# A change to a kernel

A Trainium2 kernel in raw Bass. Each change is traced through the code before it is run; then its result is given, and at the end why.

## The inputs

From the reference program:

~~~python
D_MODEL = 1024
BATCH = 1
SEQ = 128
DEPTH = 2
DEC_BATCH = 1
DEC_SEQ = 512
PAST_LEN = 128
GRID_W = 64
EPS = 1e-6
ML_HEADS = 4
ML_DIM = 64
ML_WIDTH = ML_HEADS * ML_DIM
ML_CHUNK = 128
CM_GROUPS = 4
CM_DIM = 64
CM_WIDTH = CM_GROUPS * CM_DIM
CM_CHUNK = 128
MLA_HEADS = 8
MLA_NOPE = 64
MLA_ROPE = 32
MLA_V = 64
MLA_Q_RANK = 256
MLA_KV_RANK = 256
MLA_WIDTH = MLA_HEADS * MLA_V
MLA_QBLOCK = 128
ROPE_AXIS = MLA_ROPE // 2
ROPE_THETA = 10000.0
MIX_WIDTH = ML_WIDTH + CM_WIDTH + MLA_WIDTH
IN_SPLITS = (ML_WIDTH, ML_WIDTH, ML_WIDTH, ML_WIDTH, ML_HEADS, ML_HEADS, ML_HEADS, ML_HEADS, CM_WIDTH, CM_WIDTH, MLA_Q_RANK, MLA_KV_RANK, MLA_ROPE)
IN_COLS = 4 * ML_WIDTH + 4 * ML_HEADS + 2 * CM_WIDTH + MLA_Q_RANK + MLA_KV_RANK + MLA_ROPE
PEER_HEADS = 8
PEER_NKEYS = 128
PEER_EXPERTS = PEER_NKEYS * PEER_NKEYS
PEER_DKEY = 256
PEER_TOPK = 16
PEER_TOKBLOCK = 128
kernel_name = 'hybrid_mlstm_sgu_mla_peer_diffusion_step'
~~~

The reference program's inputs, by name, type and shape:

~~~text
x_prompt: float32 [1, 128, 1024]
x_sample: float32 [1, 512, 1024]
c: float32 [1, 1024]
cache_mla_ckv: float32 [1, 2, 128, 256]
cache_mla_krope: float32 [1, 2, 128, 32]
state_mlstm_C: float32 [1, 2, 2, 4, 64, 64]
state_mlstm_n: float32 [1, 2, 2, 4, 64]
state_mlstm_m: float32 [1, 2, 2, 4]
c_ctx: float32 [1024]
norm1_g: float32 [2, 1024]
ada_w: float32 [2, 1024, 6144]
ada_b: float32 [2, 6144]
w_in: float32 [2, 1024, 2096]
mlstm_gate_b: float32 [2, 16]
cm_norm_g: float32 [2, 256]
cm_ws: float32 [2, 4, 128, 128]
cm_b: float32 [2, 4, 128]
mla_q_norm_g: float32 [2, 256]
mla_w_uq: float32 [2, 256, 768]
mla_kv_norm_g: float32 [2, 256]
mla_w_ukv: float32 [2, 256, 1024]
w_out: float32 [2, 1024, 1024]
norm2_g: float32 [2, 1024]
peer_w_q: float32 [2, 1024, 2048]
peer_subkeys: float32 [2, 2, 128, 128]
peer_u: float32 [2, 16384, 1024]
peer_v: float32 [2, 16384, 1024]
final_g: float32 [1024]
~~~

## The kernel

This version passes the check below. Parts that the changes do not touch are left out, as marked.

~~~python
import math
from contextlib import ExitStack
import numpy as np
import concourse.bass as bass
from concourse import mybir
F32 = mybir.dt.float32
F32R = mybir.dt.float32r
BF16 = mybir.dt.bfloat16
U32 = mybir.dt.uint32
ALU = mybir.AluOpType
ACT = mybir.ActivationFunctionType
AX = mybir.AxisListType
P = 128
D = 1024
# ... lines 15 to 30 left out
NKEYS = 128
# ... lines 32 to 35 left out
GB = 64
# ... lines 37 to 40 left out
TD = T - TG
NB = TD // GB
# ... lines 43 to 46 left out
BODIES = NKEYS // BODY
EXPERTS = NKEYS * NKEYS
# ... lines 49 to 59 left out
    def sem(self, name):
        if self.cleared:
            return self.cleared.pop()
        s = self.nc.alloc_semaphore(name)
        self.sems.append(s)
        return s
# ... lines 66 to 72 left out
def build_program(nc, a, o):
    K = Counts(nc)
# ... lines 75 to 90 left out
    gates_dram = nc.dram_tensor("gates_dram", [NB, P, NKEYS * GB], F32, kind="Internal").ap()
    def normalise(act, dve, pe, which, n, first=lambda: None, between=lambda t: None):
        sh, sc = 2 * which, 2 * which + 1
        xn, places = n["x_n"], n["places"]
        if act is not None:
            def high(t):
                act.wait_ge(n["ta"], t + 1)
                act.wait_ge(n["td"], t + 1)
                act.activation(n["hi"](t), n["whole"](t), ACT.Copy).then_inc(n["hs"], 1)
# ... lines 100 to 112 left out
        if dve is not None:
# ... lines 114 to 121 left out
            def low(t):
                dve.wait_ge(n["hs"], t + 1)
                dve.tensor_tensor(n["lo"](t), n["whole"](t), n["hi"](t), ALU.subtract).then_inc(n["ls"], 1)
# ... lines 125 to 152 left out
    def squares(act, sem, done, t, junk):
        act.activation(junk, x[:, t, :], ACT.Square, accum_out=ss[:, t:t + 1]).then_inc(sem, 1)
        act.wait_ge(sem, done + 1)
# ... lines 156 to 224 left out
    skT, y_gated = place(24576, ("skT", [P, 2, NKEYS], F32), ("y_gated", [P, 2, 256], F32))
# ... lines 226 to 236 left out
    topi, rest1, rest, cand = place(
        115040, ("topi", [P, NT, RH, 2, TOP], U32), ("rest1", [P, NT, NKEYS], F32), ("rest", [P, NT, NCAND], F32),
# ... lines 239 to 243 left out
    gmat, = place(88608, ("gmat", [P, 2, NKEYS, GB], F32))
    stage, hot1, hot2 = place(154656, ("stage", [P, 3, 2 * GB], F32), ("hot1", [P, HOTS, 4, NKEYS], F32),
                              ("hot2", [P, HOTS, 4, NKEYS], F32))
    iota, = place(178720, ("iota", [P, NKEYS], F32))
    v_first, = place(24576, ("v_first", [P, D], F32))
    y, v_rest = place(88608, ("y", [P, GT, D], F32), ("v_rest", [P, 3, D], F32))
    gt, v_hi, v_lo, a_hi, a_lo, dots, dots_now, u_hi = place(
        121376, ("gt", [P, 2, NB, 4, GB], F32), ("v_hi", [P, 2, D], F32R), ("v_lo", [P, 2, D], F32R),
# ... lines 252 to 268 left out
    FIRST = (0, 1, 2, 4, 8, 12, 2 * KD)
    first_mod = dict(slot=[K.sem(f"first_slot{i}") for i in range(len(FIRST) - 1)], used=K.sem("first_used"))
    with nc.Block() as block:
        @block.sync
        def _(sp):
            sp.dma_start(c_rows[:, :, :], a["c"].partition_broadcast(P)).then_inc(c_load0, 16)
            for i in range(len(FIRST) - 1):
                lo, hi = FIRST[i], FIRST[i + 1]
                sp.dma_start(first_ring[:, lo:hi, :], a["ada"][DEPTH - 1, 4 * KD + lo:4 * KD + hi].rearrange("j p d -> p j d")
# ... lines 278 to 312 left out
    K.cleared = list(K.sems)
# ... lines 314 to 327 left out
    n1 = dict(tp=K.sem("n1_psum"), ta=K.sem("n1_act"), td=K.sem("n1_dve"), rt=K.sem("n1_root"),
              xn=K.sem("n1_xn"), x_n=xn, hs=K.sem("n1_hi_ready"), ls=K.sem("n1_lo_ready"), hi=lambda t: n1_hi[:, :, t * P:(t + 1) * P], lo=lambda t: n1_lo[:, :, t * P:(t + 1) * P],
# ... lines 330 to 333 left out
    def project(l):
        def done(c):
            return NT * (c + 1) if c < CMQ else NT * CMQ + 4 * (c - CMQ + 1)
        with nc.Block() as block:
# ... lines 338 to 396 left out
            def _(act):
                def high_w(c):
                    if c >= 1:
                        act.wait_ge(w_slot[c % 2], 16 * ((c + 1) // 2))
                    if c >= 2:
                        act.wait_ge(proj_psum, done(c - 2))
# ... lines 403 to 543 left out
    def mix_and_retrieve(l):
# ... lines 545 to 560 left out
        with nc.Block() as block:
# ... lines 562 to 608 left out
            def _(pe):
# ... lines 610 to 658 left out
                def lead(n):
                    s, d, t = place_of(n)
                    span = slice(t * P, (t + 1) * P)
# ... lines 662 to 668 left out
                def middle(n):
                    s, d, t = place_of(n)
                    span = slice(t * P, (t + 1) * P)
                    pe.wait_ge(w_exp, n + 1)
                    for m in range(H):
                        hp, hh = m // 2, m % 2
                        part = slice(hp * HD, (hp + 1) * HD)
# ... lines 676 to 681 left out
                def back(n):
                    s, d, t = place_of(n)
                    span = slice(t * P, (t + 1) * P)
# ... lines 685 to 702 left out
                    for m in range(H):
                        hp, hh = m // 2, m % 2
                        h = hh * 2 + hp
                        part = slice(hp * HD, (hp + 1) * HD)
# ... lines 707 to 729 left out
                def scores(n):
                    h, t = units[n]
                    lo, hi, _ = keys(t)
# ... lines 733 to 738 left out
                    mid = min(hi, lo + 512)
                    ins = pe.matmul(ps[:, b, 0:mid - lo], q, kT[0:QK, h, lo:mid], start=True, stop=True)
                    if hi > mid:
                        ins = pe.matmul(ps[:, b + 1, 0:hi - mid], q, kT[0:QK, h, mid:hi], start=True, stop=True)
# ... lines 743 to 913 left out
            def _(act):
# ... lines 915 to 956 left out
                def exponentials(n):
                    h, t = units[n]
                    lo, hi, _ = keys(t)
# ... lines 960 to 963 left out
                    act.activation(prob[:, n % 2, 0:hi - lo],
                                   ps[:, b:b + 2, :].rearrange("p a b -> p (a b)")[:, 0:hi - lo], ACT.Exp,
                                   bias=amax[:, n % 4, 1:2], scale=SCALE, accum_out=amax[:, n % 4, 2:3]).then_inc(p_ready, 1)
                weights(0)
                for g in range(AH // 2):
                    b = 2 * (g % 2)
                    act.wait_ge(k_psum, g + 1)
                    for i in range(2):
                        part = slice(i * HD, (i + 1) * HD)
# ... lines 973 to 1120 left out
            def _(dve):
# ... lines 1122 to 1148 left out
                fwd, bwd_rows = slice(0, H), slice(32, 32 + H)
                for lo, hi in ((0, P), (P, T)):
                    dve.tensor_tensor_scan(r_b[fwd, lo:hi], one_col[fwd, :].to_broadcast([H, hi - lo]), r_f[fwd, lo:hi], 0.0, ALU.mult, ALU.add)
                    rv = slice(hi - 1, lo - 1 if lo else None, -1)
                    link(dve.tensor_tensor_scan(r_b[bwd_rows, rv], one_col[bwd_rows, :].to_broadcast([H, hi - lo]), r_f[bwd_rows, rv], 0.0,
                                                ALU.mult, ALU.add))
                link(dve.tensor_tensor(rowq[:, R_A, :], r_i[:, :], r_b[:, :], ALU.subtract))
                for lo, hi in ((0, P), (P, T)):
                    rv = slice(hi - 1, lo - 1 if lo else None, -1)
                    dve.tensor_tensor_scan(r_u[fwd, lo:hi], rowq[fwd, R_A, lo:hi], rowq[fwd, R_A, lo:hi],
                                           m0[fwd, 0:1] if lo else 0.0, ALU.max, ALU.max)
                    link(dve.tensor_tensor_scan(r_u[bwd_rows, rv], rowq[bwd_rows, R_A, rv], rowq[bwd_rows, R_A, rv],
                                                m0[bwd_rows, 0:1] if lo else 0.0, ALU.max, ALU.max))
# ... lines 1162 to 1178 left out
                for g in range(H):
                    span = slice(g * HD, (g + 1) * HD)
# ... lines 1181 to 1212 left out
                def taken(n):
# ... lines 1214 to 1219 left out
                    if s < NT - 1:
                        to = 5 if s == 0 else s + 1
                        for m in range(H):
                            hp, hh = m // 2, m % 2
                            h = hh * 2 + hp
                            part = slice(hp * HD, (hp + 1) * HD)
# ... lines 1226 to 1245 left out
                def maxima(n):
                    h, t = units[n]
                    lo, hi, _ = keys(t)
# ... lines 1249 to 1252 left out
                    link(dve.tensor_reduce(amax[:, n % 4, 0:1],
                                           ps[:, b:b + 2, :].rearrange("p a b -> p (a b)")[:, 0:hi - lo], AX.X, ALU.max))
# ... lines 1255 to 1308 left out
                def mixed_in(n):
                    c, t = out_order[n]
                    span = slice(c * 256, (c + 1) * 256)
# ... lines 1312 to 1399 left out
                                     pos12[:, :, :, :].rearrange("p n t (h s) -> p (n t) s h", **by_rank)))
                eighth, fourth, whole, start = (posw[:, n, :, :] for n in range(4))
                i_at, j_at = posf[:, 0, :, :], posf[:, 1, :, :]
                link(dve.tensor_scalar(eighth, eighth, -1.0, 0.0, ALU.add, ALU.max))
                link(dve.scalar_tensor_tensor(fourth, fourth, -6.0, eighth, ALU.add, ALU.max))
                link(dve.scalar_tensor_tensor(i_at, whole, -48.0, fourth, ALU.add, ALU.max))
                dve.tensor_scalar(eighth, i_at, 8.0, 8.0, ALU.mult, ALU.add)
                link(dve.tensor_scalar(fourth, i_at, 4.0, 24.0, ALU.mult, ALU.add))
                link(dve.scalar_tensor_tensor(eighth, i_at, 16.0, eighth, ALU.mult, ALU.min))
                link(dve.scalar_tensor_tensor(fourth, i_at, 48.0, fourth, ALU.add, ALU.min))
                link(dve.tensor_tensor(start, eighth, fourth, ALU.min))
                link(dve.tensor_tensor(j_at, whole, start, ALU.subtract))
                dve.wait_ge(gate_exp, RH)
                link(dve.tensor_reduce(gsum[:, 0, :, :].rearrange("p t h -> p (t h)"),
                                       best[:, :, :, :].rearrange("p t h s -> p (t h) s"), AX.X, ALU.add))
                dve.reciprocal(gsum[:, 1, :, :], gsum[:, 0, :, :]).then_inc(gate_sums, 1)
                flat = posf[:, :, :, :].rearrange("p a t s -> p (a t) s")
                for r in range(TOP):
                    dve.tensor_scalar(hot[:, r, :, :], flat, float(r), None, ALU.is_equal).then_inc(hot_ready, 1)
                dve.wait_ge(topf_ready, 2 * RH)
                for r in range(TOP):
                    spots = hot[:, r, :, :].rearrange("p n (s h) -> p n s h", h=RH)
                    dve.wait_ge(hot_ready, r + 1)
                    dve.tensor_tensor(spots, spots, topf[:, :, :, r, :].rearrange("p a t h -> p (a t) h").unsqueeze(2).to_broadcast([P, 2 * NT, TOP, RH]),
                                      ALU.mult).then_inc(hot_times, 1)
                dve.wait_ge(d_load, 48)
                dve.wait_ge(picked, 1)
                dve.tensor_scalar(chosen[:, :, :], ps[:, 3, 0:TG].rearrange("p (t s) -> p t s", t=GT), base[:, 0:1], None, ALU.add)
    def h_part(hl, g):
        return ((hg_hi, hg_lo) if g == 0 else (hd_hi, hd_lo))[hl]
    def h_tile(hl, t):
        if t < GT:
            return h_part(hl, 0)[:, :, t * P:(t + 1) * P]
        return h_part(hl, 1)[:, :, (t - GT) * P:(t - GT + 1) * P]
    def whole2(t):
        return norm2[:, t % 2, :].rearrange("p (k s) -> p k s", k=KD)
    out_order = [(c, t) for c in range(2) for t in range(NT)] + [
        (2, 0), (2, 1), (2, 2), (3, 0), (3, 1), (2, 3), (3, 2), (2, 4), (3, 3), (3, 4)]
    queries = [(0, 0), (1, 0), (0, 1), (1, 1)] + [(j, half) for j in range(2, 2 * RH) for half in range(2)]
    def query_at(j, half):
        return queries.index((j, half))
    d_load = K.sem("d_load")
    n2_psum = K.sem("n2_psum")
    n2_act = K.sem("n2_act")
    n2_dve = K.sem("n2_dve")
    n2_root = K.sem("n2_root")
    n2_xn = K.sem("n2_xn")
    hi_ready = K.sem("hi_ready")
    lo_ready = K.sem("lo_ready")
    pq_psum = K.sem("pq_psum")
    wq_high = K.sem("wq_high")
    wq_split = K.sem("wq_split")
    pq_taken = K.sem("pq_taken")
    sc_psum = K.sem("sc_psum")
    sc_taken = K.sem("sc_taken")
    d_chain = K.sem("d_chain")
    gate_in = K.sem("gate_in")
    gate_exp = K.sem("gate_exp")
    gate_done = K.sem("gate_done")
    top_step = K.sem("top_step")
    cand_ready = K.sem("cand_ready")
    pairs_done = K.sem("pairs_done")
    pool_chain = K.sem("pool_chain")
    topf_ready = K.sem("topf_ready")
    gate_sums = K.sem("gate_sums")
    shares_psum = K.sem("shares_psum")
    hot_ready = K.sem("hot_ready")
    hot_times = K.sem("hot_times")
    picked = K.sem("picked")
    rows_psum = K.sem("rows_psum")
    rows_back = K.sem("rows_back")
    e_load = K.sem("e_load")
    u_in = [K.sem(f"u_in{i}") for i in range(4)]
    row_in = [K.sem(f"row_in{i}") for i in range(RING)]
    staged = K.sem("staged")
    hots_ready = K.sem("hots_ready")
    hots_pool = K.sem("hots_pool")
    hots_act = K.sem("hots_act")
    far = K.sem("far")
    pool_quads = K.sem("pool_quads")
# ... lines 1480 to 1492 stand in the diff
        with nc.Block() as block:
            @block.sync
            def _(sp):
                for j in range(4):
                    sp.dma_start(u_raw[:, j, :, :], a["u"][l, j]).then_inc(u_in[j], 16)
                def store(i, b):
# ... lines 1499 to 1515 stand in the diff
                    store(i, 0)
                    store(i, 1)
                store(turns - 1, 0)
                store(turns - 1, 1)
            @block.vector
            def _(dve):
                dve.wait_ge(e_load, 16)
                dve.sem_inc(staged, 1)
                with dve.Fori(0, turns) as i:
                    dve.tensor_copy(stage[:, :, :], slots[:, :, bass.ds(i * (2 * GB), 2 * GB)]).then_inc(staged, 1)
                    dve.wait_ge(staged, i + 2)
                    for q in range(2 * quads):
                        s = q % HOTS
                        dve.wait_ge(hots_used, i * (2 * quads) + q + 1)
                        for r in range(4):
                            n = q * 4 + r
                            if r == 0:
                                dve.tensor_scalar(hot2[:, s, r, :], iota[:, :], stage[:, 1, n:n + 1], None, ALU.is_equal)
                            ins = dve.tensor_scalar(hot1[:, s, r, :], iota[:, :], stage[:, 0, n:n + 1], stage[:, 2, n:n + 1],
                                                    ALU.is_equal, ALU.mult)
                        ins.then_inc(hots_ready, 1)
                    dve.wait_ge(hots_ready, i * (2 * quads) + 2 * quads)
                    dve.wait_ge(hots_pool, i * (2 * quads) + 2 * quads)
                    dve.wait_ge(hots_act, i * (2 * quads) + 2 * quads)
            @block.gpsimd
            def _(pool):
                for s in mixer_sems:
                    pool.sem_clear(s)
                pool.wait_ge(e_load, 16)
                with pool.Fori(0, turns) as i:
                    pool.wait_ge(staged, i + 2)
                    for q in range(2 * quads):
                        pool.wait_ge(hots_used, i * (2 * quads) + q + 1)
                        pool.sem_inc(pool_quads, 1)
                        for r in range(1, 3):
                            n = q * 4 + r
                            ins = pool.tensor_scalar(hot2[:, q % HOTS, r, :], iota[:, :], stage[:, 1, n:n + 1], None, ALU.is_equal)
                        ins.then_inc(hots_pool, 1)
                for n in range(PER):
                    gather(pool, n)
            @block.tensor
            def _(pe):
                pe.sem_inc(hots_used, HOTS)
                with pe.Fori(0, turns) as i:
                    for q in range(2 * quads):
                        s = q % HOTS
                        pe.wait_ge(hots_ready, i * (2 * quads) + q + 1)
                        pe.wait_ge(hots_pool, i * (2 * quads) + q + 1)
                        pe.wait_ge(hots_act, i * (2 * quads) + q + 1)
                        pe.wait_ge(gm_taken, i * (2 * quads) + q + 1)
                        for r in range(4):
                            ins = pe.matmul(ps[:, q % 8, r * P:(r + 1) * P], hot2[:, s, r, :], hot1[:, s, r, :], start=True, stop=True)
                        ins.then_inc(hots_used, 1)
                pe.wait_ge(gm_taken, turns * 2 * quads + 1)
                for _ in range(4):
                    pe.matmul(ps[:, 0, :], hot2[:, 0, 0, :], hot1[:, 0, :, :].rearrange("p a b -> p (a b)"), start=True, stop=True)
            @block.scalar
            def _(act):
                act.sem_inc(gm_taken, 8)
                act.sem_inc(gm_stored[0], 16)
                act.sem_inc(gm_stored[1], 16)
                act.wait_ge(e_load, 16)
                with act.Fori(0, turns) as i:
                    def gather(n):
                        b, q = n // quads, n % quads
                        if q == 0:
                            act.wait_ge(gm_stored[b], i * 16 + 16)
                        act.wait_ge(hots_used, i * (2 * quads) + n + 1 + HOTS)
                        act.activation(gmat[:, 1 - b, :, q * 4:(q + 1) * 4], ps[:, n % 8, :].rearrange("p (t k) -> p k t", t=4),
                                       ACT.Copy).then_inc(gm_taken, 1)
                    act.wait_ge(staged, i + 2)
                    for q in range(2 * quads):
                        row = hot2[:, q % HOTS, 3, :]
                        act.wait_ge(hots_used, i * (2 * quads) + q + 1)
                        act.activation(row, iota[:, :], ACT.Square, bias=stage[:, 1, q * 4 + 3:q * 4 + 4], scale=-1.0).then_inc(far, 1)
                        if q >= 2:
                            gather(q - 2)
                        act.wait_ge(far, i * (2 * quads) + q + 1)
                        act.activation(row, row, ACT.Relu, bias=one_col[:, 0:1], scale=-1.0).then_inc(hots_act, 1)
                    gather(2 * quads - 2)
                    gather(2 * quads - 1)
    K.cleared = list(mixer_sems)
    v_in = [K.sem(f"v_in{i}") for i in range(4)]
    g_in = [K.sem(f"g_in{i}") for i in range(2)]
    u_high = K.sem("u_high")
    u_split = K.sem("u_split")
    v_high = K.sem("v_high")
    v_split = K.sem("v_split")
    hid_psum = K.sem("hid_psum")
    hid_act = K.sem("hid_act")
    gated = K.sem("gated")
    a_high = K.sem("a_high")
    a_ready = K.sem("a_ready")
    out_psum = K.sem("out_psum")
    row_used = K.sem("row_used")
    dots_done = K.sem("dots_done")
    dots_act = K.sem("dots_act")
    weights_now = K.sem("weights_now")
    f_chain = K.sem("f_chain")
    x_done = K.sem("x_done")
    f_squares = K.sem("f_squares")
    out_tile = K.sem("out_tile")
    w_first = K.sem("w_first")
    late_sems = u_in + row_in + gm_stored + [g_load] + [
        s for s in mixer_sems if s not in K.cleared] + K.sems[K.sems.index(gm_stored[1]) + 1:]
    early_sems = [s for s in K.sems if s not in late_sems and s not in mixer_sems]
    rested_sems = [s for s in late_sems if s not in row_in and s is not g_load]
    DOT_BODIES = BODIES // 2
    DOTS = GT * SLOTS
    def v_raw(b):
        return v_first[:, :] if b % 4 == 0 else v_rest[:, b % 4 - 1, :]
    def experts(l):
        with nc.Block() as block:
            @block.sync
            def _(sp):
                def load_u(g, b):
                    sp.wait_ge(u_split, g * BODY + b - 3)
                    sp.dma_start(u_raw[:, b % 4, :, :], a["u"][l, g * BODY + b]).then_inc(u_in[b % 4], 16)
                def load_v(g, b):
                    if b >= 4 or not isinstance(g, int):
                        sp.wait_ge(v_split, g * BODY + b - 3)
                    sp.dma_start(v_raw(b), a["v"][l, g * BODY + b]).then_inc(v_in[b % 4], 16)
                def load_g(g, q):
                    sp.wait_ge(gated, g * BODY + 4 * q - 4)
                    sp.dma_start(gt[:, q % 2, :, :, :].rearrange("p b k t -> p b (k t)"),
                                 gates_dram[:, :, bass.ds((g * BODY + 4 * q) * GB, 4 * GB)].rearrange("b p n -> p b n")
                                 ).then_inc(g_in[q % 2], 16)
                def body(g, last=False):
                    for b in range(BODY):
                        if not last or b < 4:
                            load_u(g, b + 4)
# ... lines 1647 to 1655 stand in the diff
                body(BODIES - 1, last=True)
                sp.wait_ge(hid_psum, NKEYS + 2)
                sp.dma_start(w_raw[0], a["w_first"][l]).then_inc(w_first, 16)
                sp.wait_ge(w_first, 16)
            @block.tensor
            def _(pe):
                pe.sem_inc(hid_psum, 2)
                pe.sem_inc(out_psum, 4)
                def hidden(g, b):
                    pe.wait_ge(u_split, g * BODY + b + 1)
                    if not isinstance(g, int) or g * BODY + b >= 2:
                        pe.wait_ge(a_ready, g * BODY + b - 1)
                    for k in range(KD):
                        for n, (wl, hl) in enumerate(PASSES):
                            ins = pe.matmul(ps[:, b % 2, 0:TD], (u_hi, u_lo)[wl][:, b % 2, k, :], (hd_hi, hd_lo)[hl][:, k, :],
                                            start=(k == 0 and n == 0), stop=(k == KD - 1 and n == 2))
                    ins.then_inc(hid_psum, 1)
                def outputs(g, b, first=False, last=False):
                    pe.wait_ge(v_split, g * BODY + b + 1)
                    pe.wait_ge(a_ready, g * BODY + b + 1)
                    for t in range(NT - GT):
                        for n, (al, vl) in enumerate(PASSES):
                            for half in range(2):
                                ins = pe.matmul(ps[:, 2 + 2 * t + half, :], (a_hi, a_lo)[al][:, b % 4, t * P:(t + 1) * P],
                                                (v_hi, v_lo)[vl][:, b % 2, half * 512:(half + 1) * 512],
                                                start=(first and n == 0), stop=(last and n == 2))
                        if last:
                            ins.then_inc(out_tile, 1)
                    if not last:
                        ins.then_inc(out_psum, 1)
                def body(g, first=False, last=False):
                    for b in range(BODY):
                        if not last or b < BODY - 2:
                            hidden(g, b + 2)
                        outputs(g, b, first=first and b == 0, last=last and b == BODY - 1)
                for k in range(KD):
                    pe.matmul(ps[:, 7, 0:TD], hd_hi[:, 0, 0:P], hd_hi[:, k, :], start=True, stop=True)
                hidden(0, 0)
                hidden(0, 1)
                body(0, first=True)
                with pe.Fori(1, BODIES - 1) as i:
                    body(i)
                body(BODIES - 1, last=True)
            @block.scalar
            def _(act):
                def high_u(g, b):
                    act.wait_ge(u_in[b % 4], g * 32 + b // 4 * 16 + 16)
                    act.wait_ge(hid_psum, g * BODY + b + 1)
                    act.activation(u_hi[:, b % 2, :, :], u_raw[:, b % 4, :, :], ACT.Copy).then_inc(u_high, 1)
                def high_v(g, b):
                    act.wait_ge(v_in[b % 4], g * 32 + b // 4 * 16 + 16)
                    act.wait_ge(out_psum, g * BODY + b + 3)
                    act.activation(v_hi[:, b % 2, :], v_raw(b), ACT.Copy).then_inc(v_high, 1)
                def body(g, last=False):
                    for b in range(BODY):
                        act.wait_ge(hid_psum, g * BODY + b + 3)
                        act.activation(ps[:, b % 2, 0:TD], ps[:, b % 2, 0:TD], ACT.Gelu_apprx_tanh).then_inc(hid_act, 1)
                        if not last or b < BODY - 2:
                            high_u(g, b + 2)
                        act.wait_ge(gated, g * BODY + b + 1)
                        act.wait_ge(out_psum, g * BODY + b + 1)
                        act.activation(a_hi[:, b % 4, :], ps[:, b % 2, 0:TD], ACT.Copy).then_inc(a_high, 1)
                        high_v(g, b)
                high_u(0, 0)
                high_u(0, 1)
                with act.Fori(0, DOT_BODIES) as i:
                    body(i)
                act.wait_ge(dots_done, DOT_BODIES)
                act.activation(dots[:, :, :], dots[:, :, :], ACT.Gelu_apprx_tanh).then_inc(dots_act, 1)
                with act.Fori(DOT_BODIES, BODIES - 1) as i:
                    body(i)
                body(BODIES - 1, last=True)
                act.activation(rstd[:, 14:15], one_col[:, :], ACT.Sqrt)
                for t in range(NT):
                    act.wait_ge(x_done, t + 1)
                    squares(act, f_squares, t, t, picked_rows[:, 2 + t, :])
            @block.gpsimd
            def _(pool):
                for n in range(PER, RING):
                    gather(pool, n)
                for j in range(NKEYS):
                    for n in range(RING + PER * j, min(RING + PER * (j + 1), 2 * DOTS)):
                        pool.wait_ge(row_used, n - RING + 1)
                        gather(pool, n)
                    for s in early_sems[2 * j:2 * j + 2]:
                        pool.sem_clear(s)
                pool.wait_ge(row_used, 2 * DOTS)
                for s in row_in:
                    pool.wait_ge(s, 16 * (2 * DOTS // RING))
                for s in row_in:
                    pool.dma_reset(range(s.num, s.num + 1))
                    pool.sem_clear(s)
                pool.wait_ge(x_done, 1)
                pool.sem_clear(g_load)
            @block.vector
            def _(dve):
                link = chain_of(dve, f_chain)
                def low_u(g, b):
                    dve.wait_ge(u_high, g * BODY + b + 1)
                    dve.tensor_tensor(u_lo[:, b % 2, :, :], u_raw[:, b % 4, :, :], u_hi[:, b % 2, :, :],
# ... lines 1756 to 1764 stand in the diff
                def low_a(g, b):
                    dve.wait_ge(a_high, g * BODY + b + 1)
                    dve.tensor_tensor(a_lo[:, b % 4, :], ps[:, b % 2, 0:TD], a_hi[:, b % 4, :], ALU.subtract).then_inc(a_ready, 1)
                def low_v(g, b):
                    dve.wait_ge(v_high, g * BODY + b + 1)
                    dve.tensor_tensor(v_lo[:, b % 2, :], v_raw(b), v_hi[:, b % 2, :], ALU.subtract).then_inc(v_split, 1)
                def dot(g, m):
                    row = picked_rows[:, m % RING, :]
                    dve.wait_ge(row_in[m % RING], g * (16 * BODY * PER // RING) + m // RING * 16 + 16)
                    dve.tensor_tensor_reduce(row, row, h2rows[:, m % GT, :], 1.0, 0.0, ALU.mult, ALU.add,
                                             dots_now[:, m % GT, m // GT:m // GT + 1]).then_inc(row_used, 1)
                def weigh(g, m):
                    row, to = picked_rows[:, m % RING, :], y[:, m % GT, :]
                    dve.wait_ge(row_in[m % RING], g * (16 * BODY * PER // RING) + m // RING * 16 + 16)
                    dve.wait_ge(row_used, g * (BODY * PER) + m - GT + 1)
                    dve.scalar_tensor_tensor(to, row, dots_now[:, m % GT, m // GT:m // GT + 1], to, ALU.mult, ALU.add).then_inc(row_used, 1)
                def body(g, picked_row, last=False):
                    for b in range(BODY):
                        gate(g, b)
                        picked_row(g, PER * b)
                        if not last or b < BODY - 2:
                            low_u(g, b + 2)
                        low_a(g, b)
                        picked_row(g, PER * b + 1)
                        picked_row(g, PER * b + 2)
                        low_v(g, b)
                        picked_row(g, PER * b + 3)
                each = BODY * PER // GT
                with dve.Fori(0, DOT_BODIES) as i:
                    body(i, dot)
                    dve.wait_ge(row_used, i * (BODY * PER) + BODY * PER)
                    dve.tensor_copy(dots[:, :, bass.ds(i * each, each)], dots_now[:, :, :]).then_inc(dots_done, 1)
                    dve.wait_ge(dots_done, i + 1)
                dve.wait_ge(gm_stored[1], 16 * (NB // 2) + 32)
                link(dve.memset(y[:, :, :], 0.0))
                dve.wait_ge(dots_act, 1)
                link(dve.tensor_tensor(dots[:, :, :], dots[:, :, :], gates[:, :, :], ALU.mult))
                def weights(i):
                    dve.wait_ge(row_used, i * (BODY * PER) + DOTS)
                    dve.tensor_copy(dots_now[:, :, :], dots[:, :, bass.ds(i * each, each)]).then_inc(weights_now, 1)
                    dve.wait_ge(weights_now, i + 1)
                with dve.Fori(0, BODIES - DOT_BODIES - 1) as i:
                    weights(i)
                    body(i + DOT_BODIES, weigh)
                weights(BODIES - DOT_BODIES - 1)
                body(BODIES - 1, weigh, last=True)
                dve.wait_ge(row_used, 2 * DOTS)
                dve.wait_ge(g_load, 16)
                for t in range(NT):
                    which = gate2[:, (0 if t == 0 else 1), :]
                    if t < GT:
                        add = y[:, t, :]
                        link(dve.tensor_tensor(add, add, which, ALU.mult))
                    else:
                        add = picked_rows[:, t % 2, :]
                        dve.wait_ge(out_tile, t - GT + 1)
                        at = 2 + 2 * (t - GT)
                        link(dve.tensor_tensor(add, ps[:, at:at + 2, :].rearrange("p a b -> p (a b)"), which, ALU.mult))
                    dve.tensor_tensor(x[:, t, :], x[:, t, :], add, ALU.add).then_inc(x_done, 1)
    with nc.Fori(0, DEPTH) as l:
        layer(l)
    fg = sb("fg", [P, D])
    f_load = nc.alloc_semaphore("f_load")
    f_sq = nc.alloc_semaphore("f_sq")
    f_norm = nc.alloc_semaphore("f_norm")
    f_out = nc.alloc_semaphore("f_out")
    with nc.Block() as block:
        @block.sync
        def _(sp):
            sp.dma_start(fg[:, :], a["final_g"].partition_broadcast(P)).then_inc(f_load, 16)
            for t in range(NT):
                sp.wait_ge(f_norm, t + 2)
                sp.dma_start(o["y"][t * P:(t + 1) * P, :], x[:, t, :]).then_inc(f_out, 16)
            sp.wait_ge(f_out, 16 * NT)
        @block.scalar
        def _(act):
            act.activation(rstd[:, 0:NT], ss[:, 0:NT], ACT.Sqrt, bias=eps_col[:, 0:1], scale=1.0 / D).then_inc(f_sq, 1)
        @block.vector
        def _(dve):
            dve.wait_ge(f_sq, 1)
# ... lines 1845 to 1851 left out
def constants():
# ... lines 1853 to 1868 left out
    return {
        "ident": eye, "units2": np.stack([NKEYS * eye, eye], axis=1).astype(bf16), "ident_b": eye.astype(bf16), "maskb": np.tile(maskb, (1, 1, H)).astype(bf16), "sel8": sel8, "cos_sin": cos_sin,
        "iota": np.tile(np.arange(NKEYS, dtype=f), (P, 1)),
    }
def blocks(w, width):
# ... lines 1874 to 1879 left out
def lay_out(x_prompt, x_sample, c, cache_mla_ckv, cache_mla_krope, state_mlstm_C, state_mlstm_n, state_mlstm_m,
# ... lines 1881 to 1904 left out
    return {
# ... lines 1906 to 1910 left out
        "w_in": blocks(np.concatenate([mk, mv, mo, cu, cv, cq, ckv, mq, w_small], axis=-1), 256),
        "w_first": np.roll(blocks(mk, 256)[:, 0], -1, axis=0),
# ... lines 1913 to 1919 left out
        "w_out": blocks(w_out, 256), "wq": blocks(peer_w_q, 128),
        "skT": peer_subkeys.transpose(0, 3, 1, 2),
        "u": peer_u.reshape(L, NKEYS, NKEYS, KD, P).transpose(0, 1, 4, 3, 2),
        "v": peer_v.reshape(L, NKEYS, NKEYS, D),
# ... lines 1924 to 1946 left out
~~~

## The check

Each version is built for the chip and then run in the instruction-level simulator with its race detector on. The run must end, and the outputs must be finite and agree with the reference within bounds. A version can fail by a data race, a semaphore race, a deadlock, NaN or inf, wrong values, a read of memory that it has not written, or a refusal by the build. The simulator fills memory that was never written with NaN and refuses most reads of bytes that still belong to an earlier tile. The race detector takes semaphore waits and drains, with what follows from them, as order. Queue order serves between TensorE's matmuls and transposes, except in the row-tile case below; on another engine it does not order a compute instruction's write after an earlier compute instruction's read, whatever the distance. It also counts as data races, when nothing orders them, two engines on one PSUM bank and 32-partition quadrant, reads included; two matmuls from different row tiles of one tiling mode into one bank and quadrant; and two Pool instructions in which different Q7 cores both read or both write the same 16 partitions, the cores being counted from each operand's start partition. A wait on an engine's compute instruction covers its earlier compute instructions. Most reads of SBUF or PSUM bytes last written under another tensor's name are refused, padding included.

## Change 1, to the kernel above

~~~diff
--- before.py
+++ after.py
@@ -1480,13 +1480,18 @@
     hots_used = K.sem("hots_used")
     gm_taken = K.sem("gm_taken")
     gm_stored = [K.sem(f"gm_stored{i}") for i in range(2)]
-    g_own = K.sem("g_own")
+    g_own = [K.sem(f"g_own{i}") for i in range(2)]
     g_part = K.sem("g_part")
     def gather(pool, n):
         table, m = ("u_rows", n) if n < GT * SLOTS else ("v_rows", n - GT * SLOTS)
         pool.indirect_dma_start(picked_rows[:, n % RING, :], None, a[table],
                                 bass.IndirectOffsetOnAxis(ap=chosen[:, m % GT, m // GT:m // GT + 1], axis=0)
                                 ).then_inc(row_in[n % RING], 16)
+    def first_gates(sp, q):
+        sp.dma_start(gt[:, q, 0:NB - 1, :, :].rearrange("p b k t -> p b (k t)"),
+                     gates_dram[0:NB - 1, :, 4 * q * GB:4 * (q + 1) * GB].rearrange("b p n -> p b n")
+                     ).then_inc(g_in[q], 16)
+        sp.dma_start(gt[:, q, NB - 1, :, :], gmat[:, 0, 4 * q:4 * q + 4, :]).then_inc(g_own[q], 16)
     def gate_matrices(l):
         quads = GB // 4
         turns = NB // 2
@@ -1499,17 +1504,7 @@
                     sp.wait_ge(gm_taken, i * (2 * quads) + (b + 1) * quads + 8)
                     if b == 1 and isinstance(i, int):
                         sp.wait_ge(gm_stored[0], 16 * turns + 16)
-                        sp.wait_ge(staged, turns + 1)
-                        for q in range(2):
-                            blocks = slice(4 * q, 4 * q + 4)
-                            sp.dma_start(gt[:, q, 0:NB - 1, :, :].rearrange("p b k t -> p b (k t)"),
-                                         gates_dram[0:NB - 1, :, 4 * q * GB:4 * (q + 1) * GB].rearrange("b p n -> p b n")
-                                         ).then_inc(g_in[q], 16)
-                            sp.dma_start(gt[:, q, NB - 1, :, :], gmat[:, 0, blocks, :]).then_inc(g_own, 16)
-                        sp.dma_start(v_first[:, :], a["v"][l, 0]).then_inc(v_in[0], 16)
-                        for (lo, hi), done in (((32, 80), g_part), ((0, 32), gm_stored[1]), ((80, NKEYS), gm_stored[1])):
-                            sp.dma_start(gates_dram[NB - 1, :, lo * GB:hi * GB],
-                                         gmat[:, 0, lo:hi, :].rearrange("p a b -> p (a b)")).then_inc(done, 16)
+                        first_gates(sp, 0)
                         return
                     sp.dma_start(gates_dram[i * 2 + b], gmat[:, 1 - b, :, :].rearrange("p a b -> p (a b)")).then_inc(gm_stored[b], 16)
                 with sp.Fori(0, turns - 1) as i:
@@ -1647,9 +1642,16 @@
                             load_v(g, b + 4)
                         if b % 4 == 3 and not last:
                             load_g(g, 2 + b // 4)
+                def last_gates(lo, hi):
+                    return sp.dma_start(gates_dram[NB - 1, :, lo * GB:hi * GB], gmat[:, 0, lo:hi, :].rearrange("p a b -> p (a b)"))
+                load_v(0, 0)
+                last_gates(32, 80).then_inc(g_part, 16)
+                first_gates(sp, 1)
                 sp.wait_ge(g_part, 16)
                 for b in range(1, 4):
                     load_v(0, b)
+                last_gates(0, 32).then_inc(gm_stored[1], 16)
+                last_gates(80, NKEYS).then_inc(gm_stored[1], 16)
                 sp.wait_ge(gm_stored[1], 16 * (NB // 2) + 32)
                 with sp.Fori(0, BODIES - 1) as i:
                     body(i)
@@ -1756,9 +1758,11 @@
                                       ALU.subtract).then_inc(u_split, 1)
                 low_u(0, 0)
                 low_u(0, 1)
-                dve.wait_ge(g_own, 32)
+                dve.wait_ge(g_own[0], 16)
                 def gate(g, b):
                     dve.wait_ge(g_in[b // 4], g * 16 + 16)
+                    if b == 4:
+                        dve.wait_ge(g_own[1], 16)
                     dve.wait_ge(hid_act, g * BODY + b + 1)
                     at = ps[:, b % 2, 0:TD].rearrange("p (b t) -> p b t", t=GB)
                     dve.tensor_tensor(at, at, gt[:, b // 4, :, b % 4, :], ALU.mult).then_inc(gated, 1)
~~~

### Trace

1. The diff, hunk by hunk.
   - Hunk 1: `g_own` becomes two semaphores, and a new `first_gates(sp, q)` loads half q of `gt` (five blocks from `gates_dram`, one from `gmat[:, 0, 4q:4q+4, :]`) on `g_in[q]` and `g_own[q]`.
   - Hunk 2: `store` loses `wait_ge(staged, turns + 1)`, the q = 1 half of `gt`, the `v_first` load and the three partial stores of block NB-1. It keeps `first_gates(sp, 0)`.
   - Hunk 3: the sync queue of `experts` gains `load_v(0, 0)`, `last_gates(32, 80)`, `first_gates(sp, 1)`, and after the `g_part` wait and three `load_v` calls, `last_gates(0, 32)` and `last_gates(80, NKEYS)`.
   - Hunk 4: Vector waits `g_own[0]` at the start and `g_own[1]` in `gate` at b == 4.

2. Sizes. Outputs fill banks 2 to 7 through `2 + 2 * t + half`, which fits NT - GT = 3. With 640 tokens in five tiles, GT = 2, TD = 384, NB = 6, `turns` = 3, `quads` = 16. `body` writes `PER * b + 3` last, so PER = 4; with `g * 32 + b // 4 * 16` and `g_in` rising 16 per trip, BODY = 8 and BODIES = 16.

3. Addresses, per partition.
   - `gmat` starts at 88608, each half 128 × 64 × 4 = 32768 bytes, so half 1 starts at 121376.
   - `gt` is at 121376, 2 × 6 × 4 × 64 × 4 = 12288 bytes, all over `gmat` half 1. Its q = 1 part is 127520 to 133664.
   - `y` is 88608 to 96800, over keys 0 to 31 of half 0. `v_rest` is 96800 to 109088, over keys 32 to 79.
   - `v_first` is 24576 to 28672, outside `gmat`.

4. Does `first_gates(sp, 0)` overwrite a half still being stored? Half 1 (`1 - b` with b = 0) is read by `store(2, 0)`. `sp.wait_ge(gm_stored[0], 16 * turns + 16)` asks for 64: the 16 seeded by Scalar plus three stores. All must have landed, and the wait precedes the load. The later q = 1 half comes on the same queue after the same wait.

5. Are the sources ready? Before `store(2, 1)` the queue waits `gm_taken` ≥ 64 + 32 + 8 = 104, which is the seed 8 plus all 96 activations, so `gmat[:, 0]` is complete. Blocks 0, 2 and 4 are covered by the 64 on `gm_stored[0]`. Blocks 1 and 3 use `gm_stored[1]`: Scalar at turn 2, n = 16, waits `gm_stored[1]` ≥ 2 × 16 + 16 = 48, and its later `gm_taken` increments carry that to sync. Five DRAM blocks are therefore written when either `first_gates` reads `0:NB - 1`.

6. The removed `staged` wait. It asked for 4, the last copy out of `slots`. Whether `slots` lies under `v_first` is in left-out lines. Could `load_v(0, 0)` now overwrite bytes still being read? Scalar in turn 2 runs `act.wait_ge(staged, i + 2)`, that is 4, before its last 32 `gm_taken` increments, and sync waited for all 104. The order survives without the removed line. The load also moved one block later. Its own condition `b >= 4 or not isinstance(g, int)` is false, so it waits for nothing and cannot hang.

7. `v_in[0]` counts. Only `load_v(0, 0)` adds the first 16 now, since the copy in `gate_matrices` is gone; `high_v(0, 0)` waits 16. `load_v(0, 4)` adds the second 16 after `v_split` ≥ 1, which follows Scalar's read and Vector's `low_v`. Each value is met by one set of increments. If the semaphore is a reused mixer one, Pool's `sem_clear` precedes its `hots_pool` increments, which reach sync through Tensor and Scalar.

8. `g_in[1]` and `g_own[1]`. Vector's `gate(0, 0)` to `gate(0, 3)` read `gt[:, 0]` behind `g_in[0]` ≥ 16 and `g_own[0]` ≥ 16. `gate(0, 4)` waits `g_in[1]` ≥ 16 and `g_own[1]` ≥ 16, and gates 5 to 7 follow on the same engine. The refill `load_g(0, 3)` of half 1 waits `gated` ≥ 8, so both first loads have landed and been read before it writes. Its 16 takes `g_in[1]` to 32, the value of g = 1. In a middle trip, g = 5, `g_own[1]` is still 16 and the constant wait passes. At g = 15 nothing changes.

9. Can those waits close a cycle? Sync issues `first_gates(sp, 1)` before anything except two unconditioned transfers, then waits only for `g_part`, its own DMA, and `gm_stored[1]` ≥ 80. None needs Vector. The sum is 16 + 2 × 16 from the Fori over `turns - 1` + 2 × 16 from the two `last_gates` = 80, so both 80 waits can be met, and only with every store landed.

10. Sources being overwritten in `experts`.
   - `load_v(0, 1..3)` fills keys 32 to 79, after `sp.wait_ge(g_part, 16)` for the one store reading them.
   - `first_gates(sp, 1)` reads keys 4 to 7, which lie under `y`. Does any line hold the `y` memset for it? The memset follows the first `dve.Fori(0, DOT_BODIES)`, and each body there passes the b == 4 wait on the same engine. `g_own[0]` was awaited at the start.
   - `last_gates(0, 32)` and `(80, 128)` now start after the `v_rest` loads, which touch neither range. The memset's wait for 80 covers the first. What else, if anything, lies under keys 80 to 127 is left out; `v_rest` stops at 109088.

11. DRAM block NB-1. `load_g(0, 2)` is the first reader of it, inside the Fori, after `g_part` ≥ 16 and `gm_stored[1]` ≥ 80 on sync. The Trainium skill's DMA page says that DMAs on one queue are not ordered and that only the completed semaphore is; these waits supply that for all three pieces.

12. Semaphore bookkeeping. `g_own[0]`, `g_own[1]` and `g_part` follow `gm_stored[1]`, so if newly allocated they fall in the slice `K.sems[K.sems.index(gm_stored[1]) + 1:]`, are late, and escape Pool's clearing of `early_sems` in `experts`. That matters because `g_own[1]` is now awaited until the last body. Were `g_own` still taken from the earlier `K.cleared`, it could be an early one; the slice is written for new allocations, and the exact count is in left-out lines. One more semaphore is used; the total cannot be formed.

13. Build points. Shapes in `first_gates` equal the removed ones, `g_in` exists by the time a layer is traced, `last_gates` returns the instruction for `then_inc`, and the transfers are plain SBUF and DRAM copies. No engine gains a PSUM access.

14. Weighing. No printed line leaves an access unordered. The riskiest is the delayed read of `gmat[:, 0, 4:8, :]` under the future `y`, closed by `if b == 4: dve.wait_ge(g_own[1], 16)` ahead of the memset. Remaining doubt is the unseen semaphore allocation and clearing. The forecast is a pass.

Verdict before the run: it passes the check (chance of passing: 86 in 100).

### Result

The version passed the check. It also gave the right result on a Trainium2 chip.

## Why change 1 passed

A near version failed with a semaphore race:

~~~text
SemaphoreRace: DVE (I-13403) waits for semaphore $244 g_own >= 16, which can be met by SP (I-8371) (incremented it to 16) and also by SP (I-9554) (incremented it to 32): on hardware the wait may pass after either.
~~~

From that version to this one:

~~~diff
--- before.py
+++ after.py
@@ -1481,5 +1481,5 @@
     gm_taken = K.sem("gm_taken")
     gm_stored = [K.sem(f"gm_stored{i}") for i in range(2)]
-    g_own = K.sem("g_own")
+    g_own = [K.sem(f"g_own{i}") for i in range(2)]
     g_part = K.sem("g_part")
     def gather(pool, n):
@@ -1492,5 +1492,5 @@
                      gates_dram[0:NB - 1, :, 4 * q * GB:4 * (q + 1) * GB].rearrange("b p n -> p b n")
                      ).then_inc(g_in[q], 16)
-        sp.dma_start(gt[:, q, NB - 1, :, :], gmat[:, 0, 4 * q:4 * q + 4, :]).then_inc(g_own, 16)
+        sp.dma_start(gt[:, q, NB - 1, :, :], gmat[:, 0, 4 * q:4 * q + 4, :]).then_inc(g_own[q], 16)
     def gate_matrices(l):
         quads = GB // 4
@@ -1759,9 +1759,9 @@
                 low_u(0, 0)
                 low_u(0, 1)
-                dve.wait_ge(g_own, 16)
+                dve.wait_ge(g_own[0], 16)
                 def gate(g, b):
                     dve.wait_ge(g_in[b // 4], g * 16 + 16)
                     if b == 4:
-                        dve.wait_ge(g_own, 32)
+                        dve.wait_ge(g_own[1], 16)
                     dve.wait_ge(hid_act, g * BODY + b + 1)
                     at = ps[:, b % 2, 0:TD].rearrange("p (b t) -> p b t", t=GB)
~~~

The change makes Vector await the two block NB-1 loads of `gt` separately: half 0 before the first `gate`, half 1 at `b == 4`. Before the change both loads raised one `g_own`, but Vector had a single `dve.wait_ge(g_own, 32)`. That total needs every increment of both loads, so the shared count was safe.

With the waits split, a shared count breaks. The near version kept one `g_own` and waited 16. The message says that wait can be met by SP I-8371 (to 16) and also by SP I-9554 (to 32); likely these are the two `gmat` to `gt` DMAs of `first_gates(sp, 0)` and `first_gates(sp, 1)`. No printed line makes sync await the first before issuing the second.

The deciding rule is in the Trainium skill's DMA page: up to 16 engines finish independently, and where two DMAs in flight share a semaphore, the later one's early increments can fill the earlier one's count. `gate(0, 0)` could then read half 0 before it has landed; no run shows that on a chip for the near version (not run).

`.then_inc(g_own[q], 16)`, with the waits on `g_own[0]` and `g_own[1]` at 16 each, lets one DMA alone meet each wait. This version passed the simulator and gave the right result on the chip.

The trace in hindsight. Step 8 decided it: Vector passes `g_own[0]` ≥ 16 before the first gates and `g_own[1]` ≥ 16 at b == 4. It treats the two semaphores as given and does not say that a shared count could be met by either load, which was the nearest danger; step 14 ranks the delayed read under `y` instead.

The counts 64, 104, 48 and 80 and the byte ranges recount correctly.

Steps 6, 10 and 12 touch left-out lines. The near version's message prints the name `g_own`, which points to a new allocation there, as step 12 supposed, since a recycled semaphore would keep its old name. The build accepted the semaphore total. The clean check leaves no reported conflict under keys 80 to 127.

To carry over. When one wait for the total of two DMAs is split into a wait for each, check that each DMA has its own semaphore, unless something orders the second DMA's increments after the first wait, or the issuing queue awaits the first DMA before issuing the second.
